# Scalar-engine schedule of the PEER phase: placement of the gathered-row GELU relative to the dense expert groups, with the step loop unrolled

A Trainium2 kernel in raw Bass, reviewed for correctness before it was run.

## The reference

~~~python
import jax, jax.numpy as jnp
from jax import lax
import numpy as np
D_MODEL = 1024
BATCH = 1
SEQ = 1024
DEPTH = 1
EPS = 1e-6
CONV_WIDTH = 3
D_CONV = D_MODEL
GLA_HEADS = 4
GLA_DK = D_MODEL // 2
GLA_DV = D_MODEL
GLA_HEAD_DK = GLA_DK // GLA_HEADS
GLA_HEAD_DV = GLA_DV // GLA_HEADS
GLA_LOWRANK = 16
GLA_TAU = 16.0
GLA_CHUNK = 64
PEER_HEADS = 8
PEER_NKEYS = 128
PEER_EXPERTS = PEER_NKEYS ** 2
PEER_TOPK = 16
PEER_QDIM = 256
PEER_TOK_BLOCK = 128
IN_SIZES = (D_CONV, D_CONV, D_CONV,
            GLA_DK, GLA_DK, GLA_DV, GLA_DV,
            GLA_LOWRANK, GLA_LOWRANK,
            D_MODEL, D_MODEL)
IN_SPLITS = tuple(int(s) for s in np.cumsum(IN_SIZES)[:-1])
W_IN_COLS = int(sum(IN_SIZES))
kernel_name = 'hybrid_shortconv_gla_peer_encoder_block'
def _rmsnorm(x, g):
    xf = x.astype(jnp.float32)
    xf = xf * lax.rsqrt(jnp.mean(xf * xf, axis=-1, keepdims=True) + EPS)
    return (xf * g.astype(jnp.float32)).astype(x.dtype)
def _centred_depthwise_conv(u, w, b):
    pad = CONV_WIDTH // 2
    T = u.shape[1]
    up = jnp.pad(u, ((0, 0), (pad, pad), (0, 0)))
    y = b
    for j in range(CONV_WIDTH):
        y = y + up[:, j:j + T] * w[j]
    return y
def _gla_one_direction(q, k, v, log_a):
    Bsz, T, H, dk = q.shape
    dv = v.shape[-1]
    n = T // GLA_CHUNK
    f32 = jnp.float32
    def chunks(t):
        return t.astype(f32).reshape(Bsz, n, GLA_CHUNK, H, t.shape[-1])
    q, k, v, la = chunks(q), chunks(k), chunks(v), chunks(log_a)
    b = jnp.cumsum(la, axis=2)
    b_last = b[:, :, -1]
    b_ref = b[:, :, GLA_CHUNK // 2][:, :, None]
    q_in = q * jnp.exp(b - b_ref)
    k_in = k * jnp.exp(b_ref - b)
    mask = jnp.tril(jnp.ones((GLA_CHUNK, GLA_CHUNK), dtype=bool))
    scores = jnp.einsum('bnihd,bnjhd->bnhij', q_in, k_in)
    scores = jnp.where(mask, scores, 0.0)
    o_intra = jnp.einsum('bnhij,bnjhe->bnihe', scores, v)
    k_to_end = k * jnp.exp(b_last[:, :, None] - b)
    u = jnp.einsum('bnjhd,bnjhe->bnhde', k_to_end, v)
    decay = jnp.exp(b_last)
    def step(S, inp):
        dec, uc = inp
        return dec[..., None] * S + uc, S
    S0 = jnp.zeros((Bsz, H, dk, dv), f32)
    _, S_prev = lax.scan(step, S0, (jnp.moveaxis(decay, 1, 0), jnp.moveaxis(u, 1, 0)))
    S_prev = jnp.moveaxis(S_prev, 0, 1)
    o_inter = jnp.einsum('bnihd,bnhde->bnihe', q * jnp.exp(b), S_prev)
    return (o_intra + o_inter).reshape(Bsz, T, H, dv)
def _bidirectional_gla(q, k, v, la_f, la_b):
    o_f = _gla_one_direction(q, k, v, la_f)
    def flip(t):
        return jnp.flip(t, axis=1)
    o_b = flip(_gla_one_direction(flip(q), flip(k), flip(v), flip(la_b)))
    return o_f + o_b
def _mixer(xn, w_in, conv_w, conv_b, wa_proj, decay_up_f, decay_bias_f, decay_up_b,
           decay_bias_b, gla_norm_g, wb_proj, gate_bias, w_out):
    Bsz, T, _ = xn.shape
    h = xn @ w_in
    xa, ba, ca, q, k, v, r, zf, zb, ga, gb = jnp.split(h, IN_SPLITS, axis=-1)
    ya = ba * _centred_depthwise_conv(ca * xa, conv_w, conv_b)
    out_a = ya @ wa_proj
    def heads(t, d):
        return t.reshape(Bsz, T, GLA_HEADS, d)
    qh = heads(q, GLA_HEAD_DK) * (GLA_HEAD_DK ** -0.5)
    kh = heads(k, GLA_HEAD_DK)
    vh = heads(v, GLA_HEAD_DV)
    la_f = jax.nn.log_sigmoid((zf @ decay_up_f + decay_bias_f).astype(jnp.float32)) / GLA_TAU
    la_b = jax.nn.log_sigmoid((zb @ decay_up_b + decay_bias_b).astype(jnp.float32)) / GLA_TAU
    o = _bidirectional_gla(qh, kh, vh, heads(la_f, GLA_HEAD_DK), heads(la_b, GLA_HEAD_DK))
    o = _rmsnorm(o, gla_norm_g.reshape(GLA_HEADS, GLA_HEAD_DV))
    o = o.reshape(Bsz, T, GLA_DV).astype(xn.dtype) * jax.nn.silu(r)
    out_b = o @ wb_proj
    gate_a = jax.nn.sigmoid(ga + gate_bias[0])
    gate_b = jax.nn.sigmoid(gb + gate_bias[1])
    return (gate_a * out_a + gate_b * out_b) @ w_out
def _peer(xn, wq, keys, u_tab, v_tab):
    Bsz, T, D = xn.shape
    BT = Bsz * T
    xt = xn.reshape(BT, D)
    q = (xt @ wq).reshape(BT, PEER_HEADS, 2, PEER_QDIM // 2)
    s = jnp.einsum('thpd,hpkd->thpk', q, keys).astype(jnp.float32)
    top_s, top_i = lax.top_k(s, PEER_TOPK)
    cand = (top_s[:, :, 0, :, None] + top_s[:, :, 1, None, :]).reshape(BT, PEER_HEADS, PEER_TOPK * PEER_TOPK)
    best_s, best_c = lax.top_k(cand, PEER_TOPK)
    i1 = jnp.take_along_axis(top_i[:, :, 0], best_c // PEER_TOPK, axis=-1)
    i2 = jnp.take_along_axis(top_i[:, :, 1], best_c % PEER_TOPK, axis=-1)
    experts = (i1 * PEER_NKEYS + i2).reshape(BT, PEER_HEADS * PEER_TOPK)
    gates = jax.nn.softmax(best_s, axis=-1).reshape(BT, PEER_HEADS * PEER_TOPK).astype(xn.dtype)
    nb = BT // PEER_TOK_BLOCK
    def block(args):
        xb, eb, gbk = args
        hidden = jax.nn.gelu(jnp.einsum('td,tkd->tk', xb, u_tab[eb]), approximate=False)
        return jnp.einsum('tk,tkd->td', gbk * hidden, v_tab[eb])
    out = lax.map(block, (xt.reshape(nb, PEER_TOK_BLOCK, D),
                          experts.reshape(nb, PEER_TOK_BLOCK, -1),
                          gates.reshape(nb, PEER_TOK_BLOCK, -1)))
    return out.reshape(Bsz, T, D)
def setup_inputs(seed: int = 0) -> dict:
    key = jax.random.key(seed)
    ks = jax.random.split(key, 24)
    def nrm(k, shape, scale):
        return jax.random.normal(k, shape, jnp.float32) * scale
    L = DEPTH
    return {
        'x': nrm(ks[0], (BATCH, SEQ, D_MODEL), 1.0),
        'norm1_g': 1.0 + nrm(ks[1], (L, D_MODEL), 0.02),
        'w_in': nrm(ks[2], (L, D_MODEL, W_IN_COLS), D_MODEL ** -0.5),
        'conv_w': nrm(ks[3], (L, CONV_WIDTH, D_CONV), CONV_WIDTH ** -0.5),
        'conv_b': nrm(ks[4], (L, D_CONV), 0.01),
        'wa_proj': nrm(ks[5], (L, D_CONV, D_MODEL), D_CONV ** -0.5),
        'decay_up_f': nrm(ks[6], (L, GLA_LOWRANK, GLA_DK), GLA_LOWRANK ** -0.5),
        'decay_bias_f': 1.0 + nrm(ks[7], (L, GLA_DK), 0.5),
        'decay_up_b': nrm(ks[8], (L, GLA_LOWRANK, GLA_DK), GLA_LOWRANK ** -0.5),
        'decay_bias_b': 1.0 + nrm(ks[9], (L, GLA_DK), 0.5),
        'gla_norm_g': 1.0 + nrm(ks[10], (L, GLA_DV), 0.02),
        'wb_proj': nrm(ks[11], (L, GLA_DV, D_MODEL), GLA_DV ** -0.5),
        'gate_bias': nrm(ks[12], (L, 2, D_MODEL), 0.01),
        'w_out': nrm(ks[13], (L, D_MODEL, D_MODEL), D_MODEL ** -0.5),
        'norm2_g': 1.0 + nrm(ks[14], (L, D_MODEL), 0.02),
        'peer_wq': nrm(ks[15], (L, D_MODEL, PEER_HEADS * PEER_QDIM), D_MODEL ** -0.5),
        'peer_keys': nrm(ks[16], (L, PEER_HEADS, 2, PEER_NKEYS, PEER_QDIM // 2), (PEER_QDIM // 2) ** -0.5),
        'peer_u': nrm(ks[17], (L, PEER_EXPERTS, D_MODEL), D_MODEL ** -0.5),
        'peer_v': nrm(ks[18], (L, PEER_EXPERTS, D_MODEL), (PEER_HEADS * PEER_TOPK) ** -0.5),
        'final_norm_g': 1.0 + nrm(ks[19], (D_MODEL,), 0.02),
    }
def reference(x, norm1_g, w_in, conv_w, conv_b, wa_proj, decay_up_f, decay_bias_f,
              decay_up_b, decay_bias_b, gla_norm_g, wb_proj, gate_bias, w_out, norm2_g,
              peer_wq, peer_keys, peer_u, peer_v, final_norm_g):
    for l in range(DEPTH):
        xn = _rmsnorm(x, norm1_g[l])
        x = x + _mixer(xn, w_in[l], conv_w[l], conv_b[l], wa_proj[l], decay_up_f[l],
                       decay_bias_f[l], decay_up_b[l], decay_bias_b[l], gla_norm_g[l],
                       wb_proj[l], gate_bias[l], w_out[l])
        xn = _rmsnorm(x, norm2_g[l])
        x = x + _peer(xn, peer_wq[l], peer_keys[l], peer_u[l], peer_v[l])
    return _rmsnorm(x, final_norm_g)
_drawn_inputs = setup_inputs
def setup_inputs(seed=0):
    import zlib
    import numpy as np
    out = dict(_drawn_inputs(seed))
    spreads = {}
    factors = {'conv_b': 8.0,
     'decay_up_f': 2.949,
     'decay_up_b': 2.887,
     'gla_norm_g': 8.0,
     'gate_bias': 8.0,
     'norm2_g': 8.0,
     'final_norm_g': 2.839}
    for name, (base, spread) in spreads.items():
        noise = np.random.default_rng([zlib.crc32(name.encode()), seed]).standard_normal(out[name].shape)
        drawn = base * np.exp(spread * noise) if base else spread * noise
        out[name] = __import__('jax').numpy.asarray(drawn.astype(out[name].dtype))
    for name, factor in factors.items():
        out[name] = (out[name] * factor).astype(out[name].dtype)
    return out
~~~

## The kernel before

This version passed the check below.

Parts that the change does not touch are left out, as marked.

~~~python
import numpy as np
import concourse.bass as bass
from concourse import mybir
from contextlib import ExitStack
F32 = mybir.dt.float32
F32R = mybir.dt.float32r
U32 = mybir.dt.uint32
ALU = mybir.AluOpType
ACT = mybir.ActivationFunctionType
AX = mybir.AxisListType
P = 128
T = 1024
D = 1024
NB = T // P
NC = D // P
HALF = 512
NH = 4
DK = 128
DV = 256
NE = DV // P
CH = 64
NCH = T // CH
RANK = 16
TAU = 16.0
EPS = 1e-6
PH = 8
NKEYS = 128
TOPK = 16
SLOTS = PH * TOPK
RING = 8
DB = 5
DT = DB * P
GROUP = 4
NEG = -3.4e38
S_Z, S_KQ, S_V, S_R, S_BG, S_CONV, S_AG = 0, 1, 9, 17, 25, 41, 65
class Semaphores:
    def __init__(self, nc):
        self.nc, self.taken = nc, []
    def __call__(self, name):
        self.taken.append(self.nc.alloc_semaphore(name))
# ... lines 41 to 47 left out
class Weights:
    def __init__(self, ctx, nc, sem, tag):
        self.raw = ctx.enter_context(nc.sbuf_tensor(f"w_raw_{tag}", [P, 2, NC, P], F32))
        self.hi = ctx.enter_context(nc.sbuf_tensor(f"w_hi_{tag}", [P, 2, NC, P], F32R))
        self.lo = ctx.enter_context(nc.sbuf_tensor(f"w_lo_{tag}", [P, 2, NC, P], F32R))
        self.loaded = [sem(f"w_loaded{s}_{tag}") for s in range(2)]
        self.high, self.split, self.used = sem(f"w_high_{tag}"), sem(f"w_split_{tag}"), sem(f"w_used_{tag}")
def load_weights(sp, w, stream, first, count):
    for s in range(2):
        sp.dma_start(w.raw[:, s], stream[first + s]).then_inc(w.loaded[s], 16)
    with sp.Fori(1, count // 2) as i:
        for s in range(2):
            sp.wait_ge(w.split, i * 2 + s - 1)
            sp.dma_start(w.raw[:, s], stream[bass.ds(i * 2 + (first + s), 1)].rearrange("o p k m -> (o p) k m")).then_inc(w.loaded[s], 16)
    if count % 2:
        sp.wait_ge(w.split, count - 2)
        sp.dma_start(w.raw[:, 0], stream[first + count - 1]).then_inc(w.loaded[0], 16)
def split_chunk(nc, pool, C, w, s, n, loaded16):
    pool.wait_ge(w.loaded[s], loaded16)
# ... lines 67 to 87 left out
def norm_first(nc, A, C, xn_hi, xn_lo):
    with ExitStack() as ctx:
        sb = lambda n, s, d=F32: ctx.enter_context(nc.sbuf_tensor(n, s, d))
# ... lines 91 to 96 left out
        ps = ctx.enter_context(nc.psum_tensor("n1_ps", [P, 2, 2, HALF], F32))
# ... lines 98 to 102 left out
        with nc.Block() as block:
# ... lines 104 to 140 left out
            def _(dve):
# ... lines 142 to 144 left out
                for b in range(NB):
                    nc.vector.tensor_scalar(x[:, b], x[:, b], rstd[:, b:b + 1], None, ALU.mult).then_inc(scaled, 1)
                for c in range(NC):
                    dve.wait_ge(high, c + 1)
# ... lines 149 to 161 left out
def gla_inputs(nc, A, C, xn_hi, xn_lo, qk, v, bcum):
    with ExitStack() as ctx:
        sb = lambda n, s, d=F32: ctx.enter_context(nc.sbuf_tensor(n, s, d))
# ... lines 165 to 169 left out
        ps = ctx.enter_context(nc.psum_tensor("gi_ps", [P, 4, 2, HALF], F32))
# ... lines 171 to 177 left out
        with nc.Block() as block:
# ... lines 179 to 231 left out
            def _(act):
                act.wait_ge(w.used, 1)
                nc.scalar.copy(z[:], ps[:, 0].rearrange("p a b -> p (a b)")).then_inc(z_out, 1)
                for n in range(2 * NH):
                    act.wait_ge(up_out, n + 1)
# ... lines 237 to 242 left out
                with act.Fori(0, NH) as h:
                    for s in range(2):
                        act.wait_ge(w.used, h * 2 + (s + 2))
                        C.settle(act, "act")
                        nc.scalar.mul(qk[:, bass.ds(h * 2 + s, 1)].rearrange("p o t -> p (o t)"), ps[:, s].rearrange("p a b -> p (a b)"),
                                      1.0 if s == 0 else DK ** -0.5).then_inc(out_, 1)
                act.wait_ge(summed, 2 * NH)
                with act.Fori(0, NH) as h:
# ... lines 251 to 272 left out
def gla(nc, A, C, qk, v, bcum):
    with ExitStack() as ctx:
        sb = lambda n, s, d=F32: ctx.enter_context(nc.sbuf_tensor(n, s, d))
# ... lines 276 to 284 left out
        o_ps = ctx.enter_context(nc.psum_tensor("gl_o", [P, NE, 2, HALF], F32))
        sc_ps = ctx.enter_context(nc.psum_tensor("gl_sc_ps", [P, 2, 4, P], F32))
        u_ps = ctx.enter_context(nc.psum_tensor("gl_u_ps", [P, 2, HALF], F32))[:, :, 0:DV]
# ... lines 288 to 300 left out
        REF = (CH // 2, CH - 1 - CH // 2)
        LAST = (CH - 1, 0)
        US = NCH - 1
        with nc.Block() as block:
# ... lines 305 to 348 left out
            def _(pool):
                with pool.Fori(0, NH) as h:
                    pool.wait_ge(inter, h * (2 * US))
                    C.settle(pool, "pool")
                    nc.gpsimd.tensor_copy(v_h[:], v[:, bass.ds(h, 1)].rearrange("p o b e -> p (o b) e")).then_inc(v_in, 1)
                    for d in range(2):
                        n = h * 2 + d
# ... lines 356 to 367 left out
            def _(act):
                with act.Fori(0, NH) as h:
                    for d in range(2):
# ... lines 371 to 384 left out
                        for g in range(2):
                            act.wait_ge(turned, n * 2 + (g + 1))
                            if g == 0:
                                act.wait_ge(u_done, n * US)
                            nc.scalar.copy(k_tok[:, 4 * g:4 * g + 4], sc_ps[:, g]).then_inc(tok, 1)
                    act.wait_ge(inter, h * (2 * US) + 2 * US)
                    for e in range(NE):
# ... lines 392 to 449 left out
def gla_gate(nc, A, C, xn_hi, xn_lo, o, on_hi, on_lo):
    with ExitStack() as ctx:
        sb = lambda n, s, d=F32: ctx.enter_context(nc.sbuf_tensor(n, s, d))
# ... lines 453 to 455 left out
        ps = ctx.enter_context(nc.psum_tensor("gg_ps", [P, 2, 2, HALF], F32))
        silu, mixed, high, low = (sem(f"gg_{n}") for n in ("silu", "mixed", "high", "low"))
        with nc.Block() as block:
# ... lines 459 to 472 left out
            def _(act):
                with act.Fori(0, NC // 2) as i:
# ... lines 475 to 478 left out
                    for s in range(2):
                        act.wait_ge(mixed, i * 2 + (s + 1))
                        C.settle(act, "act")
                        nc.scalar.copy(chunk(on_hi, i * 2 + s), gated[:, s]).then_inc(high, 1)
            @block.vector
            def _(dve):
# ... lines 485 to 495 left out
def branch(nc, A, C, tag, stream, bias, act_hi, act_lo, xn_hi, xn_lo, m, add):
    with ExitStack() as ctx:
        sb = lambda n, s, d=F32: ctx.enter_context(nc.sbuf_tensor(n, s, d))
# ... lines 499 to 501 left out
        ps = ctx.enter_context(nc.psum_tensor(f"{tag}_ps", [P, 2, 2, 2, HALF], F32))
# ... lines 503 to 542 left out
def conv(nc, A, C, xn_hi, xn_lo, y_hi, y_lo):
    with ExitStack() as ctx:
        sb = lambda n, s, d=F32: ctx.enter_context(nc.sbuf_tensor(n, s, d))
# ... lines 546 to 550 left out
        ps = ctx.enter_context(nc.psum_tensor("cv_ps", [P, 3, 2, HALF], F32))
        ca_out, padded, u_done, step, y_done, high, low = (sem(f"cv_{n}") for n in ("ca_out", "padded", "u_done", "step", "y_done", "high", "low"))
        flat = lambda ap: ap.rearrange("p a b -> p (a b)")
        with nc.Block() as block:
# ... lines 555 to 568 left out
            def _(act):
                with act.Fori(0, NC // 2) as i:
                    for s in range(2):
                        act.wait_ge(w.used, i * 6 + (3 * s + 1))
                        act.wait_ge(u_done, i * 2 + s)
                        nc.scalar.copy(ca[:], flat(ps[:, 0])).then_inc(ca_out, 1)
                        act.wait_ge(y_done, i * 2 + (s + 1))
                        C.settle(act, "act")
                        nc.scalar.copy(chunk(y_hi, i * 2 + s), y[:]).then_inc(high, 1)
            @block.vector
            def _(dve):
# ... lines 580 to 582 left out
                with dve.Fori(0, NC // 2) as i:
                    for s in range(2):
# ... lines 585 to 588 left out
                        dve.wait_ge(u_done, c + 1)
                        nc.vector.tensor_scalar(y[:], u[:, 0:T], C.col(24, c), C.col(48, c), ALU.mult, ALU.add).then_inc(step, 1)
                        dve.wait_ge(step, c * 3 + 1)
                        nc.vector.scalar_tensor_tensor(out=y[:], in0=u[:, 1:T + 1], scalar=C.col(32, c), in1=y[:], op0=ALU.mult, op1=ALU.add).then_inc(step, 1)
                        dve.wait_ge(step, c * 3 + 2)
                        nc.vector.scalar_tensor_tensor(out=y[:], in0=u[:, 2:T + 2], scalar=C.col(40, c), in1=y[:], op0=ALU.mult, op1=ALU.add).then_inc(step, 1)
                        dve.wait_ge(step, c * 3 + 3)
                        dve.wait_ge(w.used, i * 6 + (3 * s + 3))
                        nc.vector.tensor_tensor(y[:], flat(ps[:, 2]), y[:], ALU.mult).then_inc(y_done, 1)
# ... lines 598 to 611 left out
def out_project(nc, A, C, m, x2, ss):
    with ExitStack() as ctx:
        sb = lambda n, s, d=F32: ctx.enter_context(nc.sbuf_tensor(n, s, d))
# ... lines 615 to 620 left out
        ps = ctx.enter_context(nc.psum_tensor("op_ps", [P, 2, 2, HALF], F32))
# ... lines 622 to 625 left out
        with nc.Block() as block:
# ... lines 627 to 642 left out
            def _(act):
                def split_m(b):
                    if b >= 2:
                        act.wait_ge(made, b - 1)
                    nc.scalar.copy(m_hi[:, b % 2], m[:, :, b * P:(b + 1) * P]).then_inc(m_high, 1)
                split_m(0)
                split_m(1)
                for k in range(NC):
                    act.wait_ge(w_in[k % 2], 16 * (k // 2 + 1))
                    nc.scalar.copy(w_hi[:, k], raw[:, k % 2]).then_inc(w_high, 1)
                for b in range(NB):
                    if b + 2 < NB:
# ... lines 655 to 682 left out
def norm_second(nc, A, C, ident, x2, ss, rstd, xt_hi, xt_lo):
    with ExitStack() as ctx:
        sb = lambda n, s, d=F32: ctx.enter_context(nc.sbuf_tensor(n, s, d))
# ... lines 686 to 690 left out
        ps = ctx.enter_context(nc.psum_tensor("n2_ps", [P, 2, NC, P], F32))
        rows_in, rooted, link, scaled, turned, high, low = (sem(f"n2_{n}") for n in ("rows_in", "rooted", "link", "scaled", "turned", "high", "low"))
        made = sem("n2_made")
        with nc.Block() as block:
# ... lines 695 to 704 left out
            def _(act):
                nc.scalar.activation(root[:], ss[:], ACT.Sqrt, bias=C.eps[:, 0:1], scale=1.0 / D).then_inc(rooted, 1)
                for b in range(NB):
                    act.wait_ge(turned, b + 1)
                    nc.scalar.copy(xt_hi[b // 4][:, :, (b % 4) * P:(b % 4 + 1) * P], ps[:, b % 2]).then_inc(high, 1)
            @block.tensor
            def _(pe):
# ... lines 712 to 737 left out
def route(nc, A, C, xt_hi, xt_lo, xe_hi, xe_lo, halves, dense_gates, experts, gates):
    with ExitStack() as ctx:
        sb = lambda n, s, d=F32: ctx.enter_context(nc.sbuf_tensor(n, s, d))
# ... lines 741 to 760 left out
        q_ps = ctx.enter_context(nc.psum_tensor("rt_q_ps", [P, 2, 2, HALF], F32))
        s_ps = ctx.enter_context(nc.psum_tensor("rt_s_ps", [P, 2, NB, NKEYS], F32))
        keys_in, q_out, made, s_out, less, exped, counted, link_, searched, picked, decode = (sem(f"rt_{n}") for n in (
            "keys_in", "q_out", "made", "s_out", "less", "exped", "counted", "link", "searched", "picked", "decode"))
        LINKS = 13
        STEPS = 14
        def slots(tile, n, h):
            return tile[..., 0:n, bass.ds(h * TOPK, TOPK)]
        with nc.Block() as block:
# ... lines 770 to 789 left out
            def _(act):
                def queries(used):
                    for s in range(2):
                        act.wait_ge(w.used, used + (s + 1))
                        nc.scalar.copy(q[:, s], q_ps[:, s].rearrange("p a b -> p (a b)")).then_inc(q_out, 1)
                def head(h, more):
                    for s in range(2):
                        act.wait_ge(made, h * 2 + (s + 1))
                        act.wait_ge(searched, h + 1)
                        nc.scalar.copy(s0[:, s], s_ps[:, s]).then_inc(s_out, 1)
                    if more:
                        queries(h * 2 + 2)
# ... lines 802 to 811 left out
            def _(dve):
                with dve.Fori(0, PH // 2) as i:
                    for p in range(2):
                        h = i * 2 + p
                        steps = [0]
                        def link(ins, h=h, steps=steps):
# ... lines 818 to 820 left out
                            C.settle(dve, "dve")
                        def top16(source, left, values, indices, n, end=None):
                            for at in range(2):
                                src = source if at == 0 else left
# ... lines 825 to 867 left out
            def _(pool):
# ... lines 869 to 874 left out
                def decode_head(h, p):
                    steps = [0]
                    def link(ins):
                        steps[0] += 1
                        ins.then_inc(picked_steps, 1)
                        pool.wait_ge(picked_steps, h * STEPS + steps[0])
                        C.settle(pool, "pool")
                    pool.wait_ge(decode, h + 1)
# ... lines 883 to 911 left out
def gate_tables(nc, A, C, ident, halves, gates, gate_chunks):
    BATCH = 8
    SLOT = 4
    QUADS = P // 4
    ROUNDS = P // BATCH // SLOT
    with ExitStack() as ctx:
        sb = lambda n, s, d=F32: ctx.enter_context(nc.sbuf_tensor(n, s, d))
# ... lines 919 to 924 left out
        t_ps = ctx.enter_context(nc.psum_tensor("gt_t_ps", [P, 4, P], F32))
        BANKS = 4
        g_ps = ctx.enter_context(nc.psum_tensor("gt_g_ps", [P, BANKS, 4, NKEYS], F32))
# ... lines 928 to 930 left out
        MADE = SLOT * BATCH // 4
        with nc.Block() as block:
            @block.gpsimd
            def _(pool):
                nc.gpsimd.iota(iota[:], [[1, NKEYS]], base=0, channel_multiplier=0, allow_small_or_imprecise_dtypes=True).then_inc(counted, 1)
                for b in range(DB):
                    with pool.Fori(0, ROUNDS) as i:
                        for p in range(SLOT - 1):
                            pool.wait_ge(equaled, i * SLOT + (b * SLOT * ROUNDS + p + 1))
                            C.settle(pool, "pool")
                            nc.gpsimd.tensor_copy(gate8[:, p], cols[:, 2, bass.ds(i * (SLOT * BATCH) + p * BATCH, BATCH)]).then_inc(copied, 1)
                            pool.wait_ge(copied, i * (SLOT - 1) + (b * (SLOT - 1) * ROUNDS + p + 1))
                            nc.gpsimd.tensor_tensor(rows[:, p, 1], rows[:, p, 1], gate8[:, p].unsqueeze(2).to_broadcast([P, BATCH, NKEYS]),
                                                    ALU.mult).then_inc(gated_pool, 1)
            @block.tensor
            def _(pe):
                for b in range(DB):
                    if b:
                        pe.wait_ge(cols_out, b)
                    for n, tile in enumerate((halves[:, 0, b], halves[:, 1, b], gates[:, b])):
                        last = nc.tensor.transpose(t_ps[:, n], tile, ident[:])
                    last.then_inc(turned, 1)
                    with pe.Fori(0, ROUNDS) as i:
                        for q in range(MADE):
                            p = q * 4 // BATCH
                            if q % 2 == 0 and p < SLOT - 1:
                                pe.wait_ge(gated_pool, i * (SLOT - 1) + (b * (SLOT - 1) * ROUNDS + p + 1))
                            elif q % 2 == 0:
                                pe.wait_ge(gated_dve, i + (b * ROUNDS + 1))
                            pe.wait_ge(out_, i * MADE + (b * QUADS + q + 1))
                            for t in range(4):
                                at = q % 2 * 4 + t
                                last = nc.tensor.matmul(g_ps[:, q % BANKS, t], rows[:, p, 1, at], rows[:, p, 0, at], start=(t == 0), stop=(t == 3),
                                                        skip_group_check=True)
                            last.then_inc(made, 1)
            @block.vector
            def _(dve):
                dve.sem_inc(made, MADE)
                dve.wait_ge(counted, 1)
                for b in range(DB):
# ... lines 971 to 974 left out
                    dve.wait_ge(cols_out, b + 1)
                    C.settle(dve, "dve")
                    with dve.Fori(0, ROUNDS) as i:
                        for p in range(SLOT):
                            tokens = bass.ds(i * (SLOT * BATCH) + p * BATCH, BATCH)
                            dve.wait_ge(made, i * MADE + (b * QUADS + (p + 1) * BATCH // 4))
                            nc.vector.tensor_tensor(rows[:, p], iota[:].unsqueeze(1).unsqueeze(1).to_broadcast([P, 2, BATCH, NKEYS]),
                                                    cols[:, 0:2, tokens].unsqueeze(3).to_broadcast([P, 2, BATCH, NKEYS]), ALU.is_equal).then_inc(equaled, 1)
                        dve.wait_ge(equaled, i * SLOT + (b * SLOT * ROUNDS + SLOT))
                        nc.vector.tensor_tensor(rows[:, p, 1], rows[:, p, 1], cols[:, 2, tokens].unsqueeze(2).to_broadcast([P, BATCH, NKEYS]),
                                                ALU.mult).then_inc(gated_dve, 1)
            @block.scalar
            def _(act):
                act.sem_inc(out_, BANKS)
                for b in range(DB):
                    for n in range(2):
                        if b:
                            act.wait_ge(stored[n], 16 * b)
                        with act.Fori(0, QUADS // 2 // BANKS) as i:
                            for p in range(BANKS):
                                act.wait_ge(made, i * BANKS + (b * QUADS + n * QUADS // 2 + p + 1 + MADE))
                                C.settle(act, "act")
                                nc.scalar.copy(table[:, n, :, bass.ds((i * BANKS + p) * 4, 4)].rearrange("p k t -> p t k"), g_ps[:, p]).then_inc(out_, 1)
            @block.sync
            def _(sp):
# ... lines 1000 to 1005 left out
def peer(nc, A, C, x2, rstd, xd_hi, xd_lo, experts, gates, gate_chunks):
    GROUPS = NKEYS // GROUP
    SIZES = (24, 24, 24, 24, 32)
    GU = max(SIZES)
    STEPS = len(SIZES)
    REST = GROUPS - (NB - DB) * 2 * STEPS
    assert REST >= 0 and sum(SIZES) == SLOTS and not any(n % RING for n in SIZES) and len(set(SIZES[:-1])) == 1 and STEPS % 2 == 1
    TURNS = DB * 2
    BANKS = 4
    with ExitStack() as ctx:
        sb = lambda n, s, d=F32: ctx.enter_context(nc.sbuf_tensor(n, s, d))
# ... lines 1017 to 1019 left out
        v_raw = sb("pe_v_raw", [P, 2, D])
        v_hi, v_lo = sb("pe_v_hi", [P, GROUP, D], F32R), sb("pe_v_lo", [P, GROUP, D], F32R)
        g_in = sb("pe_g_in", [P, 2, DT])
        a = sb("pe_a", [P, DT])
        a_hi, a_lo = sb("pe_a_hi", [P, GROUP, DT], F32R), sb("pe_a_lo", [P, GROUP, DT], F32R)
        ring = sb("pe_ring", [P, RING, D])
        xt = sb("pe_xt", [P, D])
        acc = xt
        g2 = sb("pe_g2", [P, D])
        index = sb("pe_index", [P, 3, GU], U32)
        hidden = sb("pe_hidden", [P, 3, GU])
        weight = sb("pe_weight", [P, SLOTS])
        h_ps = ctx.enter_context(nc.psum_tensor("pe_h_ps", [P, 2, 2 * HALF], F32))
        o_ps = ctx.enter_context(nc.psum_tensor("pe_o_ps", [P, BANKS, HALF], F32))
        ring_in = [sem(f"pe_ring_in{s}") for s in range(RING)]
        u_in, v_in, gate_in = ([sem(f"pe_{n}_in{s}") for s in range(2)] for n in ("u", "v", "g"))
        (rows_in, used, indexed, gelued, xt_ready, weighed, zeroed, summed, u_high, u_split, v_high, v_split,
         h_done, act_done, gated, a_high, a_split, o_done, added) = (sem(f"pe_{n}") for n in (
             "rows_in", "used", "indexed", "gelued", "xt_ready", "weighed", "zeroed", "summed", "u_high", "u_split", "v_high",
             "v_split", "h_done", "act_done", "gated", "a_high", "a_split", "o_done", "added"))
        CREDIT = GU
        def steps_of(loop, body):
            with loop(0, STEPS // 2) as i:
                for p in range(2):
                    body(i * 2 + p, SIZES[0], p)
            body(STEPS - 1, SIZES[-1], 2)
        def row_of(table, c):
            return table[bass.ds(c, 1)].rearrange("o p k -> (o p) k")
        with nc.Block() as block:
            @block.sync
# ... lines 1050 to 1065 left out
                    for p in range(2):
                        sp.wait_ge(a_split, i * 2 + (p + 1))
                        sp.wait_ge(v_split, i * 2 + (p + 1))
                        load_gate_and_v(p, i * 2 + (p + 2))
                        sp.wait_ge(u_split, i * 2 + (p + 3))
                        load_u(p, row_of(ut, i * 2 + (p + 4)))
                for p in range(2):
                    sp.wait_ge(a_split, NKEYS - 3 + p)
                    sp.wait_ge(v_split, NKEYS - 3 + p)
                    load_gate_and_v(p, NKEYS - 2 + p)
                    sp.wait_ge(u_split, NKEYS - 1 + p)
                    load_u(p, ut[p])
            @block.gpsimd
            def _(pool):
                def u_low(s, c):
                    pool.wait_ge(u_high, c + 1)
                    nc.gpsimd.tensor_tensor(u_lo[:, s], u_raw[:, s], u_hi[:, s].bitcast(F32), ALU.subtract).then_inc(u_split, 1)
                u_low(0, 0)
                u_low(1, 1)
                with pool.Fori(0, NB - DB) as b:
                    for side, table in enumerate((A["peer_u"], A["peer_v"])):
                        def step(k, size, place, b=b, side=side, table=table):
                            g = b * (2 * STEPS) + side * STEPS + k
                            rows = b * (2 * SLOTS) + side * SLOTS + k * SIZES[0]
                            pool.wait_ge(indexed, g + 1)
                            for j in range(GROUP + 1):
                                for n in range(j * size // 8, (j + 1) * size // 8 if j < GROUP else size):
                                    pool.wait_ge(used, rows + (n + 1 + CREDIT - RING))
                                    C.settle(pool, "pool")
                                    nc.gpsimd.indirect_dma_start(ring[:, n % RING], None, table,
                                                                 bass.IndirectOffsetOnAxis(index[:, place, n:n + 1], 0)).then_inc(ring_in[n % RING], 16)
                                if j < GROUP:
                                    u_low(j % 2, g * GROUP + (j + 2))
                        steps_of(pool.Fori, step)
                with pool.Fori(GROUPS - REST, GROUPS) as g:
                    for j in range(GROUP):
                        u_low(j % 2, g * GROUP + (j + 2))
            @block.scalar
            def _(act):
                def u_high_part(s, in16):
                    act.wait_ge(u_in[s], in16)
                    nc.scalar.copy(u_hi[:, s], u_raw[:, s]).then_inc(u_high, 1)
                act.wait_ge(used, CREDIT)
                u_high_part(0, 16)
                u_high_part(1, 16)
                def dense(g):
                    for j in range(GROUP):
                        c = g * GROUP + j
                        act.wait_ge(h_done, c + 1)
                        nc.scalar.activation(a[:], h_ps[:, j % 2, 0:DT], ACT.Gelu).then_inc(act_done, 1)
                        act.wait_ge(u_in[j % 2], g * (GROUP // 2 * 16) + (16 * (j // 2 + 2)))
                        nc.scalar.copy(u_hi[:, j % 2], u_raw[:, j % 2]).then_inc(u_high, 1)
                        act.wait_ge(v_in[j % 2], g * (GROUP // 2 * 16) + (16 * (j // 2 + 1)))
                        act.wait_ge(o_done, g * TURNS)
                        nc.scalar.copy(v_hi[:, j], v_raw[:, j % 2]).then_inc(v_high, 1)
                        act.wait_ge(gated, c + 1)
                        nc.scalar.copy(a_hi[:, j], g_in[:, j % 2]).then_inc(a_high, 1)
                with act.Fori(0, NB - DB) as b:
                    for side in range(2):
                        def step(k, size, place, b=b, side=side):
                            g = b * (2 * STEPS) + side * STEPS + k
                            rows = b * (2 * SLOTS) + side * SLOTS + k * SIZES[0]
                            act.wait_ge(used, rows + (CREDIT - SIZES[0]))
                            C.settle(act, "act")
                            nc.scalar.copy(index[:, place, 0:size], experts[:, bass.ds(b, 1), bass.ds(k * SIZES[0], size)]
                                           .rearrange("q o k -> q (o k)")).then_inc(indexed, 1)
                            dense(g)
                            if side == 0:
                                act.wait_ge(used, rows + (CREDIT + size))
                                C.settle(act, "act")
                                nc.scalar.activation(weight[:, bass.ds(k * SIZES[0], size)], hidden[:, place, 0:size], ACT.Gelu).then_inc(gelued, 1)
                        steps_of(act.Fori, step)
                with act.Fori(GROUPS - REST, GROUPS) as g:
                    dense(g)
            @block.tensor
            def _(pe):
                def hidden_of(g, j):
                    pe.wait_ge(u_split, g * GROUP + (j + 1))
                    if j >= 2:
                        pe.wait_ge(act_done, g * GROUP + (j - 1))
                    for k in range(NC):
                        for i, (u, x) in enumerate(((u_hi, xd_hi), (u_hi, xd_lo), (u_lo, xd_hi))):
                            for n, (c0, c1) in enumerate(((0, HALF), (HALF, DT))):
                                last = nc.tensor.matmul(h_ps[:, j % 2, c0:c1], u[:, j % 2, k], x[n][:, k], start=(k == 0 and i == 0),
                                                        stop=(k == NC - 1 and i == 2))
                    last.then_inc(h_done, 1)
                def out_of(g):
                    pe.wait_ge(v_split, g * GROUP + GROUP)
                    pe.wait_ge(a_split, g * GROUP + GROUP)
                    for n in range(TURNS):
                        tb, half = n // 2, n % 2
                        before = max(m for m in range(-TURNS, n) if m % TURNS % BANKS == n % BANKS)
                        pe.wait_ge(added, g * TURNS + (before + 1 + BANKS))
                        for j in range(GROUP):
                            for i, (x, v) in enumerate(((a_hi, v_hi), (a_hi, v_lo), (a_lo, v_hi))):
                                last = nc.tensor.matmul(o_ps[:, n % BANKS], x[:, j, tb * P:(tb + 1) * P], v[:, j, half * HALF:(half + 1) * HALF],
                                                        start=(j == 0 and i == 0), stop=(j == GROUP - 1 and i == 2))
                        last.then_inc(o_done, 1)
                hidden_of(0, 0)
                hidden_of(0, 1)
                with pe.Fori(0, GROUPS - 1) as g:
                    for j in range(2, GROUP + 2):
                        hidden_of(g, j)
                    out_of(g)
                hidden_of(GROUPS - 1, 2)
                hidden_of(GROUPS - 1, 3)
                out_of(GROUPS - 1)
            @block.vector
            def _(dve):
                nc.vector.memset(weight[:], 0.0).then_inc(used, CREDIT)
                dve.sem_inc(added, BANKS)
                dve.wait_ge(rows_in, 16)
                def dense_v(g, j):
                    dve.wait_ge(v_high, g * GROUP + (j + 1))
                    nc.vector.tensor_tensor(v_lo[:, j], v_raw[:, j % 2], v_hi[:, j].bitcast(F32), ALU.subtract).then_inc(v_split, 1)
                def dense_gate(g, j):
                    c = g * GROUP + j
                    dve.wait_ge(gate_in[j % 2], g * (GROUP // 2 * 16) + (16 * (j // 2 + 1)))
                    dve.wait_ge(act_done, c + 1)
                    nc.vector.tensor_tensor(g_in[:, j % 2], a[:], g_in[:, j % 2], ALU.mult).then_inc(gated, 1)
                def dense_low(g, j):
                    dve.wait_ge(a_high, g * GROUP + (j + 1))
                    nc.vector.tensor_tensor(a_lo[:, j], g_in[:, j % 2], a_hi[:, j].bitcast(F32), ALU.subtract).then_inc(a_split, 1)
                def dense_add(g, n):
                    place = x2[:, n // 2, (n % 2) * HALF:(n % 2 + 1) * HALF]
                    dve.wait_ge(o_done, g * TURNS + (n + 1))
                    nc.vector.tensor_tensor(place, o_ps[:, n % BANKS], place, ALU.add).then_inc(added, 1)
                def group(g, size, gathered):
                    dense = [step for j in range(GROUP) for step in ((dense_gate, dense_v, j), (dense_low, None, j))]
                    dense += [(dense_add, None, n) for n in range(TURNS)]
                    for at, (first, second, j) in enumerate(dense):
                        for n in range(at * size // len(dense), (at + 1) * size // len(dense)):
                            gathered(n)
                        first(g, j)
                        if second:
                            second(g, j)
                with dve.Fori(0, NB - DB) as b:
                    row = x2[:, bass.ds(b + DB, 1)].rearrange("p o d -> p (o d)")
                    dve.wait_ge(summed, b)
                    nc.vector.scalar_tensor_tensor(out=xt[:], in0=row, scalar=rstd[:, bass.ds(b + DB, 1)], in1=g2[:], op0=ALU.mult, op1=ALU.mult).then_inc(xt_ready, 1)
                    dve.wait_ge(xt_ready, b + 1)
                    C.settle(dve, "dve")
                    def dots(k, size, place, b=b):
                        rows = b * (2 * SLOTS // RING * 16) + k * (SIZES[0] // RING * 16)
                        dve.wait_ge(gelued, b * STEPS + (k - place if place < 2 else 0))
                        def dot(n):
                            dve.wait_ge(ring_in[n % RING], rows + (n // RING + 1) * 16)
                            nc.vector.tensor_tensor_reduce(out=ring[:, n % RING], in0=ring[:, n % RING], in1=xt[:], scale=1.0, scalar=0.0, op0=ALU.mult,
                                                           op1=ALU.add, accum_out=hidden[:, place, n:n + 1]).then_inc(used, 1)
                        group(b * (2 * STEPS) + k, size, dot)
                    steps_of(dve.Fori, dots)
                    dve.wait_ge(gelued, (b + 1) * STEPS)
                    nc.vector.memset(acc[:], 0.0).then_inc(zeroed, 1)
                    nc.vector.tensor_tensor(weight[:], weight[:], gates[:, bass.ds(b, 1)].rearrange("p o k -> p (o k)"), ALU.mult).then_inc(weighed, 1)
                    dve.wait_ge(weighed, b + 1)
                    dve.wait_ge(zeroed, b + 1)
                    C.settle(dve, "dve")
                    def sums(k, size, place, b=b):
                        rows = b * (2 * SLOTS // RING * 16) + (SLOTS // RING * 16) + k * (SIZES[0] // RING * 16)
                        def add(n):
                            dve.wait_ge(ring_in[n % RING], rows + (n // RING + 1) * 16)
                            dve.wait_ge(used, b * (2 * SLOTS) + SLOTS + k * SIZES[0] + (CREDIT + n - 1))
                            into = acc[:] if n % 2 else row
                            nc.vector.scalar_tensor_tensor(out=into, in0=ring[:, n % RING], scalar=weight[:, bass.ds(k * SIZES[0] + n, 1)] if place < 2
                                                           else weight[:, k * SIZES[0] + n:k * SIZES[0] + n + 1],
                                                           in1=into, op0=ALU.mult, op1=ALU.add).then_inc(used, 1)
                        group(b * (2 * STEPS) + STEPS + k, size, add)
                    steps_of(dve.Fori, sums)
                    dve.wait_ge(used, (b + 1) * (2 * SLOTS) + CREDIT)
                    nc.vector.tensor_tensor(row, row, acc[:], ALU.add).then_inc(summed, 1)
                with dve.Fori(GROUPS - REST, GROUPS) as g:
                    group(g, 0, None)
def final_norm(nc, A, C, x2, out):
    with ExitStack() as ctx:
        sb = lambda n, s, d=F32: ctx.enter_context(nc.sbuf_tensor(n, s, d))
# ... lines 1241 to 1269 left out
def build(nc, A, gate_chunks, out):
    with ExitStack() as ctx:
        C = Consts(ctx, nc)
        def sb(c, n, shape, d=F32, side=None):
            return c.enter_context(nc.sbuf_tensor(n, shape, d, side=side) if side else nc.sbuf_tensor(n, shape, d))
        with ExitStack() as mixer:
            C.place_mixers(mixer, nc)
            m = sb(mixer, "qk_then_o_then_m", [P, NC, T])
            with ExitStack() as normed:
# ... lines 1279 to 1285 left out
                with ExitStack() as g:
# ... lines 1287 to 1290 left out
                    branch(nc, A, C, "ba", "stream_a", 56, hi, lo, xn_hi, xn_lo, m, True)
            x2 = sb(ctx, "x2", [P, NB, D], side="right")
            ss, rstd = sb(ctx, "ss2", [P, NB], side="right"), sb(ctx, "rstd2", [P, NB], side="right")
            out_project(nc, A, C, m, x2, ss)
        with ExitStack() as second:
            xd_hi, xd_lo = sb(second, "xd_hi", [P, NC, HALF], F32R), sb(second, "xd_lo", [P, NC, HALF], F32R)
            xe_hi, xe_lo = sb(second, "xe_hi", [P, NC, DT - HALF], F32R), sb(second, "xe_lo", [P, NC, DT - HALF], F32R)
            experts, gates = sb(second, "experts", [P, NB - DB, SLOTS], U32), sb(second, "gates", [P, NB - DB, SLOTS])
            with ExitStack() as routed:
                ident = sb(routed, "ident", [P, P])
# ... lines 1301 to 1310 left out
def kernel(**inputs):
    import concourse.bacc as bacc
    from concourse.bass_utils import run_bass_kernel_spmd
    I = {k: np.asarray(a) for k, a in inputs.items()}
# ... lines 1315 to 1345 left out
    A = {n: nc.dram_tensor(f"in_{n}", a.shape, mybir.dt.from_np(a.dtype), kind="ExternalInput").ap() for n, a in arrays.items()}
    out = nc.dram_tensor("out_x", (T, D), F32, kind="ExternalOutput").ap()
    gate_chunks = nc.dram_tensor("gate_chunks", (NKEYS, P, DT), F32, kind="Internal").ap()
# ... lines 1349 to 1351 left out
class Consts:
    NCOL = 72
    def __init__(self, ctx, nc):
        self.eps = ctx.enter_context(nc.sbuf_tensor("c_eps", [P, 1], F32))
        self.begun = ctx.enter_context(nc.semaphore("c_begun"))
        self.passed = {e: ctx.enter_context(nc.semaphore(f"c_passed_{e}")) for e in ("act", "dve", "pool")}
    def place_mixers(self, ctx, nc):
        sb = lambda n, s, d=F32: ctx.enter_context(nc.sbuf_tensor(n, s, d))
# ... lines 1360 to 1363 left out
        self.mask = sb("c_mask", [P, 2, P])
    def settle(self, engine, name):
        engine.sem_inc(self.passed[name], 1)
    def col(self, first, c):
        return self.cols[:, bass.ds(c + first, 1)]
    def norm1_g(self, c):
# ... lines 1370 to 1373 left out
~~~

## The change

The Scalar engine used to finish a dense group and then wait for all of that step's gathered dot products before applying GELU to them. The new schedule delays the GELU of step k-1 into the middle of step k's dense group, so its input is ready long before it is needed and the engine does not stall. The last step's GELU is issued at the start of the second side, just after the first index copy there. The five steps are written out in Python, so the weight slices become static and, of the loops around the steps, only the loop over token blocks stays dynamic.

~~~diff
--- before.py
+++ after.py
@@ -1107,9 +1107,9 @@
                     nc.scalar.copy(u_hi[:, s], u_raw[:, s]).then_inc(u_high, 1)
                 act.wait_ge(used, CREDIT)
                 u_high_part(0, 16)
                 u_high_part(1, 16)
-                def dense(g):
+                def dense(g, between=None):
                     for j in range(GROUP):
                         c = g * GROUP + j
                         act.wait_ge(h_done, c + 1)
                         nc.scalar.activation(a[:], h_ps[:, j % 2, 0:DT], ACT.Gelu).then_inc(act_done, 1)
@@ -1119,23 +1119,28 @@
                         act.wait_ge(o_done, g * TURNS)
                         nc.scalar.copy(v_hi[:, j], v_raw[:, j % 2]).then_inc(v_high, 1)
                         act.wait_ge(gated, c + 1)
                         nc.scalar.copy(a_hi[:, j], g_in[:, j % 2]).then_inc(a_high, 1)
+                        if j == GROUP // 2 and between:
+                            between()
+                def indices(b, side, k, size, place):
+                    act.wait_ge(used, b * (2 * SLOTS) + side * SLOTS + k * SIZES[0] + (CREDIT - SIZES[0]))
+                    C.settle(act, "act")
+                    nc.scalar.copy(index[:, place, 0:size], experts[:, bass.ds(b, 1), bass.ds(k * SIZES[0], size)]
+                                   .rearrange("q o k -> q (o k)")).then_inc(indexed, 1)
+                def gelu_rows(b, k):
+                    size, first, place = SIZES[k], k * SIZES[0], k % 2 if k < STEPS - 1 else 2
+                    act.wait_ge(used, b * (2 * SLOTS) + (first + size + CREDIT))
+                    nc.scalar.activation(weight[:, first:first + size], hidden[:, place, 0:size], ACT.Gelu).then_inc(gelued, 1)
                 with act.Fori(0, NB - DB) as b:
-                    for side in range(2):
-                        def step(k, size, place, b=b, side=side):
-                            g = b * (2 * STEPS) + side * STEPS + k
-                            rows = b * (2 * SLOTS) + side * SLOTS + k * SIZES[0]
-                            act.wait_ge(used, rows + (CREDIT - SIZES[0]))
-                            C.settle(act, "act")
-                            nc.scalar.copy(index[:, place, 0:size], experts[:, bass.ds(b, 1), bass.ds(k * SIZES[0], size)]
-                                           .rearrange("q o k -> q (o k)")).then_inc(indexed, 1)
-                            dense(g)
-                            if side == 0:
-                                act.wait_ge(used, rows + (CREDIT + size))
-                                C.settle(act, "act")
-                                nc.scalar.activation(weight[:, bass.ds(k * SIZES[0], size)], hidden[:, place, 0:size], ACT.Gelu).then_inc(gelued, 1)
-                        steps_of(act.Fori, step)
+                    for k, size in enumerate(SIZES):
+                        indices(b, 0, k, size, k % 2 if k < STEPS - 1 else 2)
+                        dense(b * (2 * STEPS) + k, (lambda b=b, k=k: gelu_rows(b, k - 1)) if k else None)
+                    for k, size in enumerate(SIZES):
+                        indices(b, 1, k, size, k % 2 if k < STEPS - 1 else 2)
+                        if k == 0:
+                            gelu_rows(b, STEPS - 1)
+                        dense(b * (2 * STEPS) + (STEPS + k))
                 with act.Fori(GROUPS - REST, GROUPS) as g:
                     dense(g)
             @block.tensor
             def _(pe):
~~~

## The check

The check is the build for the chip, then a run in the instruction-level simulator with its race detector on. The run must end, and the outputs must be finite and agree with the reference within bounds. The ways it can end:

A. it passes
B. a data race: two accesses to the same memory (SBUF, PSUM or DRAM) that nothing orders, a PSUM bank conflict among them
C. a semaphore race: a wait that different increments can meet, or an increment or clear that is not ordered with a wait and can change what the wait sees
D. deadlock or hang: instructions wait on each other for ever, whether the build finds the cycle, the simulator stops, or the run times out
E. NaN or inf turns up in an output or on the way
F. wrong values: finite, but they differ from the reference by more than the check allows
G. a read of memory that was never written or still holds another tile's data, or an access out of bounds
H. the build refuses the kernel: no space, an operand or instruction that the hardware rules do not allow, or a check of the builder such as low-precision accumulation
I. the chip stops the program with an error

## The review, before the run

Constants: `SIZES` is (24, 24, 24, 24, 32), STEPS = 5, GROUP = 4, TURNS = 10, CREDIT = 32 and REST = 32 - 30 = 2. Only the Scalar program of `peer` changes. The Vector, GPSIMD, Tensor and Sync programs keep their waits, so every wait that counts `gelued` or `indexed` must be met by the new order.

**`indexed` and `index`.** `indices` waits for `used` at rows + 8, as before. With the initial credit of 32, this means every row up to step k-2 is consumed before its place is rewritten. There are ten increments per block in the same order, and GPSIMD's `pool.wait_ge(indexed, g + 1)` matches. Safe.

**`weight` and the input of `gelu_rows`.** The wait is `b*256 + first + size + 32`. For step 0 that is 56, which is exactly the 24 dots plus the credit. The reads of `hidden[:, place, 0:size]` are therefore ordered after the dots. The slices are static and cover 0..127. The missing `settle` matches other static operands. Safe.

**Last GELU of a block.** `gelu_rows(b, STEPS - 1)` waits for `used` at 160 when b = 0, which is all 128 dots. It comes before `dense` of group 5. Vector waits `gelued >= (b + 1) * STEPS` before its own group 5, so this placement is consistent.

**`gelued` inside the first side.** Vector starts each dot step with `dve.wait_ge(gelued, b * STEPS + (k - place if place < 2 else 0))`. In `steps_of`, k = i*2 + p and place = p, so the value is b*5 + 2i. The waits for k = 0..4 at b = 0 are 0, 0, 2, 2, 0. Step 2 therefore needs two increments, the GELUs of steps 0 and 1, before Vector enters `group` for that step.

- In the old order the GELU of step 1 followed `dense(1)` and preceded `dense(2)`, so the count was 2 in time.
- In the new order `gelu_rows(b, 0)` runs inside `dense(1)`, and `gelu_rows(b, 1)` runs inside `dense(2)` through `if j == GROUP // 2 and between`. That point comes after the j = 2 copy.
- To get there, Scalar must pass `act.wait_ge(gated, c + 1)` for c = 8, 9, 10, which are the values 9, 10, 11.
- `gated` is incremented only by Vector's `dense_gate`. Groups 0 and 1 bring it to 8. The ninth increment belongs to group 2, behind the `gelued` wait.

In the first block Scalar stops at `gated >= 9` with the count at 8. Vector stops at `gelued >= 2` with the count at 1. Each needs the other to move.

No other increment of `gelued` exists. The initial credits go to `used` and `added` only. Nothing later in Scalar's stream can run past the blocked wait, because its program is in order.

The dependency itself does not require this. Step 2 reuses `hidden` place 0, so it needs only the GELU of step 0, a count of 1. The existing wait is rounded up to the pair boundary, which was harmless in the old order. A wait of k-1 for k >= 2 would fit the new schedule.

**Up to the stop.** Groups 0 and 1 run as before. Scalar's `o_done >= 20` at group 2 is met, because Tensor's `out_of(1)` needs only splits and adds that Vector makes in group 1. The stop therefore comes at the `gated` wait. Tensor, GPSIMD and Sync then run out of work behind `act_done`, `u_high` and `a_split`.

**Build, space and numerics.** No new tiles are added. Integer starts in `bass.ds` were already used for the last step. The arithmetic is unchanged. No PSUM bank changes its writer or reader.

The place that deserves the least trust is the pair-rounded `gelued` wait at the head of `dots`, set against the GELU now issued inside `dense(2)`.

Chances: A 2%, B 1%, C 1%, D 94%, E 0%, F 1%, G 0%, H 1%, I 0%.

Forecast: D

## The result

The version deadlocked.

~~~text
DeadlockException: Deadlock detected!
simulate(): machine quiescent with 7 timeline(s) still parked — deadlock:
  core 0 I-12007: parked on SemWait { wait: SyncWait { sync_type: semaphore, id: 121, ant_name: Some("pe_gelued"), wait_mode: sem_ge_reg, wait_value: None, wait_reg: Some("DVE_tmp_9994") }, receive_overhead_ns: 11 }
  core 0 I-7100: parked on SemWait { wait: SyncWait { sync_type: semaphore, id: 134, ant_name: Some("pe_a_split"), wait_mode: sem_ge_reg, wait_value: None, wait_reg: Some("SP_tmp_7097") }, receive_overhead_ns: 0 }
  core 0 I-7239: parked on SemWait { wait: SyncWait { sync_type: semaphore, id: 126, ant_name: Some("pe_u_high"), wait_mode: sem_ge_reg, wait_value: None, wait_reg: Some("Pool_tmp_7236") }, receive_overhead_ns: 35 }
  core 0 I-7241: parked on DeviceAcquire { device: Engine { engine: Pool, component: WAIT_STAGE }, role: OTHER, parts: DeviceParts { mask: 65535, mode: 0 } }
  core 0 I-8686: parked on SemWait { wait: SyncWait { sync_type: semaphore, id: 132, ant_name: Some("pe_gated"), wait_mode: sem_ge_reg, wait_value: None, wait_reg: Some("Activation_tmp_8668") }, receive_overhead_ns: 8 }
  core 0 I-8688: parked on DeviceAcquire { device: Engine { engine: Activation, component: WAIT_STAGE }, role: OTHER, parts: DeviceParts { mask: 65535, mode: 0 } }
  core 0 I-9415: parked on SemWait { wait: SyncWait { sync_type: semaphore, id: 127, ant_name: Some("pe_u_split"), wait_mode: sem_ge_reg, wait_value: None, wait_reg: Some("PE_tmp_9411") }, receive_overhead_ns: 12 }
  Core 0: ACT waits for DVE, DVE waits for ACT.
  The program has branches, so an instruction said to be still to come may never run.
  Core 0: ACT is stuck at I-8686 (TensorCopy, kernel.py:1122): pe_gated (Sem132) is 8 and must be >= 9. DVE I-10021 (TensorTensor, kernel.py:1190) adds 1 on each pass of its loop, and DVE is stuck in that loop at I-12007; 27 more instructions would add to it.
  Core 0: DVE is stuck at I-12007 (FusedRegOps, just before kernel.py:1218): pe_gelued (Sem121) is 1 and must be >= 2. ACT I-8643 (Activation, kernel.py:1133) adds 1 on each pass of its loop, and ACT is stuck in that loop at I-8686; 4 more instructions would add to it.
  Core 0: PL is stuck at I-7239 (TensorTensor, kernel.py:1082): pe_u_high (Sem126) is 11 and must be >= 12. ACT I-8537 (TensorCopy, kernel.py:1117) adds 1 on each pass of its loop, and ACT is stuck in that loop at I-8686; 43 more instructions would add to it.
[cut]
~~~

## The repair

A later version passed the same check. Against the failing version:

~~~diff
--- before.py
+++ after.py
@@ -1099,18 +1099,19 @@
                         steps_of(pool.Fori, step)
                 with pool.Fori(GROUPS - REST, GROUPS) as g:
                     for j in range(GROUP):
                         u_low(j % 2, g * GROUP + (j + 2))
             @block.scalar
             def _(act):
                 def u_high_part(s, in16):
                     act.wait_ge(u_in[s], in16)
                     nc.scalar.copy(u_hi[:, s], u_raw[:, s]).then_inc(u_high, 1)
+                act.sem_inc(gelued, 2)
                 act.wait_ge(used, CREDIT)
                 u_high_part(0, 16)
                 u_high_part(1, 16)
                 def dense(g, between=None):
                     for j in range(GROUP):
                         c = g * GROUP + j
                         act.wait_ge(h_done, c + 1)
                         nc.scalar.activation(a[:], h_ps[:, j % 2, 0:DT], ACT.Gelu).then_inc(act_done, 1)
                         act.wait_ge(u_in[j % 2], g * (GROUP // 2 * 16) + (16 * (j // 2 + 2)))
@@ -1206,26 +1207,26 @@
                             second(g, j)
                 with dve.Fori(0, NB - DB) as b:
                     row = x2[:, bass.ds(b + DB, 1)].rearrange("p o d -> p (o d)")
                     dve.wait_ge(summed, b)
                     nc.vector.scalar_tensor_tensor(out=xt[:], in0=row, scalar=rstd[:, bass.ds(b + DB, 1)], in1=g2[:], op0=ALU.mult, op1=ALU.mult).then_inc(xt_ready, 1)
                     dve.wait_ge(xt_ready, b + 1)
                     C.settle(dve, "dve")
                     def dots(k, size, place, b=b):
                         rows = b * (2 * SLOTS // RING * 16) + k * (SIZES[0] // RING * 16)
-                        dve.wait_ge(gelued, b * STEPS + (k - place if place < 2 else 0))
+                        dve.wait_ge(gelued, b * STEPS + (k + 1))
                         def dot(n):
                             dve.wait_ge(ring_in[n % RING], rows + (n // RING + 1) * 16)
                             nc.vector.tensor_tensor_reduce(out=ring[:, n % RING], in0=ring[:, n % RING], in1=xt[:], scale=1.0, scalar=0.0, op0=ALU.mult,
                                                            op1=ALU.add, accum_out=hidden[:, place, n:n + 1]).then_inc(used, 1)
                         group(b * (2 * STEPS) + k, size, dot)
                     steps_of(dve.Fori, dots)
-                    dve.wait_ge(gelued, (b + 1) * STEPS)
+                    dve.wait_ge(gelued, b * STEPS + (STEPS + 2))
                     nc.vector.memset(acc[:], 0.0).then_inc(zeroed, 1)
                     nc.vector.tensor_tensor(weight[:], weight[:], gates[:, bass.ds(b, 1)].rearrange("p o k -> p (o k)"), ALU.mult).then_inc(weighed, 1)
                     dve.wait_ge(weighed, b + 1)
                     dve.wait_ge(zeroed, b + 1)
                     C.settle(dve, "dve")
                     def sums(k, size, place, b=b):
                         rows = b * (2 * SLOTS // RING * 16) + (SLOTS // RING * 16) + k * (SIZES[0] // RING * 16)
                         def add(n):
                             dve.wait_ge(ring_in[n % RING], rows + (n // RING + 1) * 16)
~~~

## Which parts matter

Each of these was run through the same check:

- only the part of the repair at lines 1108 to 1108 (from `act.wait_ge(used, CREDIT)`) of the failing version: failed with a data race ("RaceCondition: Single-core race (core 0) / WRITE(pe_xt) without proper synchronization with prior op READ(pe_xt) which is DVE instruction #1861, but this WRITE is only synchronized with DVE instructions through #1843. / Prior Instruction I-10461 : DVE TENSOR_TENSOR_REDUCE wait:S[pe_ring_in7]>=R[DVE_tmp_10432] out=[dt.float32@pe_ring_set+7168:[[8192, 128], [1, 1024]], dt.float32@pe_hidden_set+95:[[96, 128], [1, 1]]] in=[dt.float32@pe_ring_set+7168:[[8192, 128], [1, 1024]], dt.float32@pe_xt_set:[[1024, 128], [1, 1024]], 0, 1] isa_opcode=174 verify=True op_")
- only the part of the repair at lines 1215 to 1215 (from `dve.wait_ge(gelued, b * STEPS + (k - place if place < 2 else 0))`) of the failing version: deadlocked, as before
- only the part of the repair at lines 1222 to 1222 (from `dve.wait_ge(gelued, (b + 1) * STEPS)`) of the failing version: deadlocked, as before
- the repair without its part at lines 1108 to 1108 (from `act.wait_ge(used, CREDIT)`) of the failing version: deadlocked, as before
- the repair without its part at lines 1215 to 1215 (from `dve.wait_ge(gelued, b * STEPS + (k - place if place < 2 else 0))`) of the failing version: passed the check
- the repair without its part at lines 1222 to 1222 (from `dve.wait_ge(gelued, (b + 1) * STEPS)`) of the failing version: failed with a data race ("RaceCondition: Single-core race (core 0) / WRITE(pe_xt) without proper synchronization with prior op READ(pe_xt) which is DVE instruction #1861, but this WRITE is only synchronized with DVE instructions through #1843. / Prior Instruction I-10467 : DVE TENSOR_TENSOR_REDUCE wait:S[pe_ring_in7]>=R[DVE_tmp_10438] out=[dt.float32@pe_ring_set+7168:[[8192, 128], [1, 1024]], dt.float32@pe_hidden_set+95:[[96, 128], [1, 1]]] in=[dt.float32@pe_ring_set+7168:[[8192, 128], [1, 1024]], dt.float32@pe_xt_set:[[1024, 128], [1, 1024]], 0, 1] isa_opcode=174 verify=True op_")

## Why

The fault is a wait in the Vector program that the change left alone. It asks for one GELU more than the new Scalar order can supply at that point. The wait is `dve.wait_ge(gelued, b * STEPS + (k - place if place < 2 else 0))`, at the head of each dot step.

In `steps_of`, the paired steps have k = i*2 + p and place = p. In the first block the five steps therefore wait for 0, 0, 2, 2 and 0. Step 2 asks for two increments, the GELUs of steps 0 and 1. The old Scalar order issued the GELU of step 1 after `dense(1)` and before `dense(2)`, so two were there.

In the new order `gelu_rows(b, k - 1)` is passed as `between` and runs inside step k's `dense`, after the j = 2 copy. The two programs in the first block then read as follows.

- **Scalar:** `dense` of group 1 issues the GELU of step 0, so `gelued` is 1. `dense` of group 2 reaches `act.wait_ge(gated, c + 1)` with c = 8 and must see 9. Only after the j = 0, 1 and 2 copies comes `gelu_rows(b, 1)`, which would raise `gelued` to 2.
- **Vector:** groups 0 and 1 raise `gated` to 8. Then comes the step 2 wait for `gelued` >= 2. Only after it comes `dense_gate(2, 0)`, the ninth increment.

Scalar waits for an increment behind Vector's wait, and Vector waits for one behind Scalar's. The tool prints these numbers: `pe_gated (Sem132) is 8 and must be >= 9` and `pe_gelued (Sem121) is 1 and must be >= 2`.

The other engines only follow. `u_high` has had 2 + 4 + 4 + 1 = 11 increments, so GPSIMD lacks the twelfth. Tensor then lacks `u_split`, and Sync lacks `a_split`.

The repair has three lines. `act.sem_inc(gelued, 2)` gives a credit of 2. The step wait becomes k + 1, and the end-of-side wait becomes `b * STEPS + (STEPS + 2)`. Less the credit, step k now waits for k - 1 real GELUs in the first block. That covers the previous use of its `hidden` place: step 2 needs only step 0. The end wait still means all five GELUs of the block. This cures the order rather than hiding it.

The runs of parts separate the lines.

- **The credit breaks the cycle.** Without it, both the old and the new step waits deadlock. With the new form and no credit, step 0 would wait for 1, while the first GELU sits inside group 1.
- **The end wait must rise with the credit.** With the old `(b + 1) * STEPS`, the first block needs only three real GELUs. Vector may then run `nc.vector.memset(acc[:], 0.0)`, where `acc = xt`, with no wait ordering it after the last dots that read `xt`. The race report names `pe_hidden_set+95`, which is place 2, n = 31 (2*32 + 31): the last dot of the 32-row step.
- **The new step wait is not needed to pass.** The repair without it passed. From the code, another path gives that order: `gelu_rows` of step k-2 precedes the j = 3 copy of group k-1, and `dense_low` waits for that copy's `a_high` before step k begins. No run isolates this path.

A repair without a credit, in which the step wait asks for k - 1 from k = 2 on, would state the same dependency (not run). The evidence does not say whether the new schedule is faster.

## On a chip

It would hang on a chip too: the two in-order programs wait on semaphore values that only the other can raise, and no other increment of `gelued` or `gated` appears. The Trainium skill's page "Debugging Trainium Hangs" lists an unsatisfiable set of semaphore waits as a cause of hangs, and the run would end at the execution timeout. This was not run on a chip.

## The review in hindsight

The review was right in both letter and cause. The deciding step was working out the unchanged Vector wait trip by trip, "0, 0, 2, 2, 0", and setting it against the new place of the GELU "after the j = 2 copy". It then counted `gated` to 8 and `gelued` to 1, which are the numbers the tool printed.

Its remark that step 2 "needs only the GELU of step 0" agrees with the repair, whose step wait less the credit is k - 1.

One detail is wrong. The review says Tensor, GPSIMD and Sync stop "behind `act_done`, `u_high` and `a_split`", but Tensor parked on `u_split`. The code shows it: the Gelu for c = 8 had already raised `act_done` to 9, which lets `hidden_of(2, 2)` through. `hidden_of(2, 3)` then needs `u_split` >= 12, while GPSIMD had stopped at 11. This does not affect the forecast.

## What to carry to other kernels

When an instruction is moved later in one engine's program, list every wait on its semaphore in the other engines and evaluate each per trip. A wait rounded up to a pair of steps can be harmless in the old order and close a cycle in the new one. If a credit is added to such a semaphore, raise every wait that stands for "all done" by the same amount, and evaluate every other wait on it again: here the credit without that ended the deadlock and brought a data race on a buffer reused under another name.
